# A change to a kernel

A Trainium2 kernel in Tile for eight cores. Each change is traced through the code before it is run; then its result is given, and at the end why.

## The inputs

From the reference program:

~~~python
D_MODEL = 1024
BATCH = 1
SEQ = 128
DEPTH = 2
DEC_BATCH = 1
DEC_SEQ = 256
PAST_LEN = 128
GRID_W = 64
N_MIXERS = 2
N_ATTN_LAYERS = (DEPTH + 1) // 2
N_FOURIER_LAYERS = DEPTH // 2
N_HEADS = 8
HEAD_DIM = 64
V_DIM = 2 * HEAD_DIM
Q_WIDTH = N_HEADS * 2 * HEAD_DIM
K_WIDTH = N_HEADS * 2 * HEAD_DIM
V_WIDTH = N_HEADS * V_DIM
QKV_WIDTH = Q_WIDTH + K_WIDTH + V_WIDTH
ROPE_BASE = 10000.0
Q_BLOCK = 128
N_FOURIER_GROUPS = 8
FOURIER_GROUP_DIM = D_MODEL // N_FOURIER_GROUPS
N_EXPERT_GROUPS = 4
EXPERTS_PER_GROUP = 8
N_EXPERTS = N_EXPERT_GROUPS * EXPERTS_PER_GROUP
D_EXPERT = 256
TOP_K_IN_GROUP = 2
N_MOD = 6
LN_EPS = 1e-5
DEEPNORM_ALPHA = (2.0 * DEPTH) ** 0.25
DEEPNORM_BETA = (8.0 * DEPTH) ** -0.25
kernel_name = "hybrid_diffattn_fnet_hmoe_diffusion_step"
_drawn_inputs = setup_float32
def setup_float32(seed: int = 0) -> dict:
    key = jax.random.key(0)
    ks = jax.random.split(key, 24)
    f32 = jnp.float32
    d = D_MODEL
    def nrm(k, shape, scale):
        return jax.random.normal(k, shape, f32) * scale
    return {
        "x_prompt": nrm(ks[0], (BATCH, SEQ, d), 1.0),
        "x_sample": nrm(ks[1], (DEC_BATCH, DEC_SEQ, d), 1.0),
        "cache_k": nrm(ks[2], (DEC_BATCH, N_ATTN_LAYERS, PAST_LEN, N_HEADS, 2 * HEAD_DIM), 1.0),
        "cache_v": nrm(ks[3], (DEC_BATCH, N_ATTN_LAYERS, PAST_LEN, N_HEADS, V_DIM), 1.0),
        "c": nrm(ks[4], (DEC_BATCH, d), 1.0),
        "c_ctx": nrm(ks[5], (d,), 1.0),
        "w_ada": nrm(ks[6], (DEPTH, d, N_MOD * d), d ** -0.5),
        "b_ada": nrm(ks[7], (DEPTH, N_MOD * d), 0.02),
        "ln_gain": 1.0 + nrm(ks[8], (DEPTH, 2, d), 0.02),
        "ln_bias": nrm(ks[9], (DEPTH, 2, d), 0.02),
        "w_qkv": nrm(ks[10], (N_ATTN_LAYERS, d, QKV_WIDTH), d ** -0.5),
        "w_attn_out": nrm(ks[11], (N_ATTN_LAYERS, V_WIDTH, d), V_WIDTH ** -0.5 * DEEPNORM_BETA),
        "lambda_q1": nrm(ks[12], (N_ATTN_LAYERS, HEAD_DIM), 0.1),
        "lambda_k1": nrm(ks[13], (N_ATTN_LAYERS, HEAD_DIM), 0.1),
        "lambda_q2": nrm(ks[14], (N_ATTN_LAYERS, HEAD_DIM), 0.1),
        "lambda_k2": nrm(ks[15], (N_ATTN_LAYERS, HEAD_DIM), 0.1),
        "subln_gain": 1.0 + nrm(ks[16], (N_ATTN_LAYERS, V_DIM), 0.02),
        "w_fourier_out": nrm(ks[17], (N_FOURIER_LAYERS, d, d), d ** -0.5 * DEEPNORM_BETA),
        "w_router_group": nrm(ks[18], (DEPTH, d, N_EXPERT_GROUPS), d ** -0.5),
        "w_router_expert": nrm(ks[19], (DEPTH, d, N_EXPERTS), d ** -0.5),
        "w_expert_gate": nrm(ks[20], (DEPTH, N_EXPERTS, d, D_EXPERT), d ** -0.5),
        "w_expert_up": nrm(ks[21], (DEPTH, N_EXPERTS, d, D_EXPERT), d ** -0.5),
        "w_expert_down": nrm(ks[22], (DEPTH, N_EXPERTS, D_EXPERT, d), D_EXPERT ** -0.5 * DEEPNORM_BETA),
    }
def setup_float32(seed=0):
    import zlib
    import numpy as np
    out = dict(_drawn_inputs(seed))
    spreads = {}
    factors = {'lambda_q1': 3.578, 'lambda_q2': 8.0, 'lambda_k2': 3.019, 'subln_gain': 5.857}
    for name, (base, spread) in spreads.items():
        noise = np.random.default_rng([zlib.crc32(name.encode()), seed]).standard_normal(out[name].shape)
        drawn = base * np.exp(spread * noise) if base else spread * noise
        out[name] = __import__('jax').numpy.asarray(drawn.astype(out[name].dtype))
    for name, factor in factors.items():
        out[name] = (out[name] * factor).astype(out[name].dtype)
    return out
def setup_inputs():
    return {k: jnp.asarray(v).astype(jnp.bfloat16) for k, v in setup_float32(0).items()}
~~~

## The kernel

This version passes the check below. Parts that the changes do not touch are left out, as marked.

~~~python
import math
import numpy as np
import ml_dtypes
import concourse.bass as bass
import concourse.tile as tile
from concourse import mybir
F32 = mybir.dt.float32
BF = mybir.dt.bfloat16
ALU = mybir.AluOpType
ACT = mybir.ActivationFunctionType
AX = mybir.AxisListType
G8 = [list(range(8))]
# ... lines 13 to 15 left out
LAM_INIT = 0.8 - 0.6 * math.exp(0.0)
# ... lines 17 to 19 left out
        "w_expert_gate": (None, R8, None, None),
        "w_expert_up": (None, R8, None, None),
        "w_expert_down": (None, R8, None, None),
    }
def _consts():
    b = ml_dtypes.bfloat16
    c = {}
    c["ident"] = np.eye(128).astype(b)
    rot = np.zeros((128, 128))
    cosT = np.zeros((128, 256))
    sinT = np.zeros((128, 256))
    inv = 10000.0 ** (-np.arange(16) / 16.0)
    t = np.arange(256)
    for p in range(128):
        w = p % 64
        axis, r = w // 32, w % 32
        f = r % 16
        pos = (t // 64) if axis == 0 else (t % 64)
        cosT[p] = np.cos(pos * inv[f])
        sinT[p] = np.sin(pos * inv[f])
        if r < 16:
            rot[p, p + 16] = -1.0
        else:
            rot[p, p - 16] = 1.0
    c["rotT"] = rot.T.astype(b)
    c["cs"] = np.concatenate([cosT, sinT], 1).astype(np.float32)
    i = np.arange(128)
    ang = 2 * np.pi * ((i[:, None] * i[None, :]) % 128) / 128
    c["cd"] = np.concatenate([np.cos(ang), -np.sin(ang)], 1).astype(b)
    def seq(S, n):
        k = np.arange(S)
        a = 2 * np.pi * ((k[:, None] * k[None, :]) % S) / S
        sc = 1.0 / math.sqrt(S * 128.0)
        C = (np.cos(a) * sc).reshape(S, 8, 1, n)
        Sn = (np.sin(a) * sc).reshape(S, 8, 1, n)
        return np.concatenate([C, Sn], 2).reshape(S, 8 * 2 * n).astype(b)
    c["seqP"] = seq(128, 16)
    c["seqS"] = seq(256, 32).reshape(8, 2, 16, -1).transpose(0, 2, 1, 3).reshape(256, -1).copy()
    sel = np.zeros((4, 4, 128))
    for j in range(4):
        sel[j, j, :] = 1.0
    c["sel"] = sel.reshape(4, 512).astype(b)
    return c
class Stream:
    pass
def kernel(tc, ins, outs):
    nc = tc.nc
    cst = {k: nc.inline_tensor(v, name="kc_" + k) for k, v in _consts().items()}
    E = mybir.EngineType
# ... lines 69 to 109 stand in the diff
        kw = {} if bufs is None else {"bufs": bufs}
        return W.tile(shape, dt, name=name, tag=tag or name, **kw)
    def ps(tag, shape, dt=F32):
        cnt[0] += 1
        return PS.tile(shape, dt, name=f"ps{cnt[0]}", tag="ps" + tag, bufs=PSB[tag])
    def ld(shape, dt, src, name, tag=None):
        t = sb(shape, dt, name, tag)
        SY.dma_start(out=t[:], in_=src)
        return t
    streams = []
    for name, n, T_, cond in (("P", 16, 128, 0), ("S", 32, 256, 1)):
        s = Stream()
        s.name, s.n, s.T, s.cond, s.nt = name, n, T_, cond, T_ // 128
        streams.append(s)
    SP_, SS = streams
    A.preload_act_table_set("natural_log_exp_and_others")
    paced = []
    def after(d, other):
        tc.add_manual_dep(d.ins, other.ins.name, mybir.DependencyInfo(mybir.DependencyClass.Sync, mybir.DependencyReason.DATA), reason="pace")
    def pdma(out, src):
        d = SY.dma_start(out=out, in_=src)
        if len(paced) >= PACE:
            after(d, paced[-PACE])
        paced.append(d)
        return d
    crow = sb([16, 128], BF, "crow")
    SY.dma_start(out=crow[0:8, :], in_=ins["c_ctx"][:].rearrange("(k p) -> k p", p=128))
# ... lines 137 to 143 stand in the diff
        l, m0, m1 = GRP[ix]
        w = (m1 - m0) * 128
        t = sb([128, 8, w], BF, f"wada{ix}", tag=("wada0", "wada", "wf")[ix])
        kn = 8 if w == 256 else 4
        for k0 in range(0, 8, kn):
            pdma(t[:, k0:k0 + kn, :],
                 ins["w_ada"][l, k0 * 128:(k0 + kn) * 128, bass.ds(pid * w + m0 * 1024, w)].rearrange("(k p) c -> p k c", p=128))
        wada[ix] = t
    ld_ada(0)
# ... lines 153 to 158 stand in the diff
    ld_qkv(0)
    epst = sb([128, 1], F32, "epst")
    V.memset(epst[:], EPS)
    ones = sb([128, 128], BF, "ones")
    V.memset(ones[:], 1.0 / 1024)
    one1 = sb([1, 128], BF, "one1")
    V.memset(one1[:], 1.0)
    def rsqrt(out, v, scale=1.0):
        A.activation(out, v, ACT.Ln, bias=epst[0:v.shape[0], :], scale=scale)
        A.activation(out, out, ACT.Exp, scale=-0.5)
    def gather(out_ap, in_ap, pat, stream, kind="repeat", sizes=None):
        phys = out_ap.to_physical() if isinstance(out_ap, bass.MultiPartitionAP) else out_ap
        with tc.collective(replica_groups=G8, shared_outs=[phys], sems=1, stream=stream) as cc:
# ... lines 172 to 177 stand in the diff
    V.tensor_scalar(sg[:], sg[:], 1.0, None, ALU.add)
    V.reciprocal(sg[:], sg[:])
    V.tensor_tensor(sg[:], crow[:], sg[:], ALU.mult)
    V.tensor_copy(sch[:, 0, :], sg[:])
    V.tensor_tensor(sch[:, 1, :], sg[:], sch[:, 0, :], ALU.subtract)
    pt = ps("S", [128, 2, 16], BF)
    for a in range(2):
        T.transpose(pt[:, a, :], sch[:, a, :], ident[0:16, 0:16])
    scT = sb([128, 2, 2, 8], BF, "scT")
    V.tensor_copy(scT[:].rearrange("p a c k -> p (a c k)"), pt[:].rearrange("p a c -> p (a c)"))
    bT = sb([128, 2, 6, 8], F32, "bT")
    mod = {}
    def ada_mm(ix, tag):
        l, m0, m1 = GRP[ix]
        nl = m1 - m0
        pm = ps(tag, [128, nl, 2, 2])
        for i in range(nl):
            for k in range(8):
                T.matmul(pm[:, i, :, :], lhsT=wada[ix][:, k, i * 128:(i + 1) * 128], rhs=scT[:, :, :, k], start=(k == 0), stop=(k == 7))
        mine = sb([128, nl, 2], F32, f"adam{ix}")
        part = sb([128, nl, 2], F32, f"adap{ix}")
# ... lines 199 to 205 stand in the diff
        l, m0, m1 = GRP[ix]
        nl = m1 - m0
        allm = mod[("all", ix)]
        d = sb([128, 2, nl, 8], F32, f"mod{ix}")
        V.tensor_tensor(
            d[:].rearrange("p c m k -> p c (m k)"), allm[:].rearrange("p r i c -> p c (r i)"),
            bT[:, l, m0:m1, :].rearrange("p m k -> p (m k)").unsqueeze(1).to_broadcast([128, 2, nl * 8]), ALU.add)
        for m in range(m0, m1):
            if m in (1, 4):
                V.tensor_scalar(d[:, :, m - m0, :], d[:, :, m - m0, :], 1.0, None, ALU.add)
            mod[(l, m)] = d[:, :, m - m0, :]
    for s in streams:
        s.xnT = sb([128, 8, s.T], BF, "xnT" + s.name, tag="fH" + s.name)
        s.hT = sb([128, 8, s.T], BF, "hT" + s.name, tag="act" + s.name)
        s.xn = []
    def lnx_stats(s, t):
        st = sb([128, 2, 6], F32, f"bst{s.name}{t}")
        for h in range(2):
            V.bn_stats(st[:, h, :], s.x[:, t, h * 512:(h + 1) * 512])
        mv = sb([128, 2], F32, f"bmv{s.name}{t}")
        V.bn_aggr(mv[:], st[:])
        rs = sb([128, 2], F32, f"brs{s.name}{t}")
        rsqrt(rs[:, 0:1], mv[:, 1:2])
# ... lines 229 to 245 stand in the diff
    cs = ld([128, 2, 256], F32, cst["cs"][:, :].rearrange("p (a t) -> p a t", a=2), "cs")
    rotT = ld([128, 128], BF, cst["rotT"][:, :], "rotT")
# ... lines 248 to 256 stand in the diff
    SY.dma_start(out=rows1[64:65, :], in_=ins["subln_gain"][:, :])
    for s, nm in ((SP_, "x_prompt"), (SS, "x_sample")):
        s.xo = sb([s.n, 1024], BF, "xo" + s.name, tag="fhr" + s.name)
        SY.dma_start(out=s.xo[:], in_=ins[nm][0, bass.ds(pid * s.n, s.n), :])
    ld_ada(1)
    wo = sb([128, 8, 1024], BF, "wo")
    for h0 in range(0, 8, 2):
        pdma(wo[:, h0:h0 + 2, :], ins["w_attn_out"][0, h0 * 128:(h0 + 2) * 128, :].rearrange("(h p) d -> p h d", p=128))
    sel = ld([4, 4, 128], BF, cst["sel"][:, :].rearrange("k (j m) -> k j m", j=4), "sel")
    wrb = sb([128, 2, 8, 36], BF, "wrb")
    for l in range(2):
        SY.dma_start(out=wrb[:, l, :, 0:4], in_=ins["w_router_group"][l, :, :].rearrange("(k p) c -> p k c", p=128))
        SY.dma_start(out=wrb[:, l, :, 4:36], in_=ins["w_router_expert"][l, :, :].rearrange("(k p) c -> p k c", p=128))
    wr = sb([128, 2, 8, 36], F32, "wr")
    wg, wu, wd = [], [], []
    def ld_exp(l):
        wg.append(sb([128, 4, 8, 256], BF, f"wg{l}"))
        wu.append(sb([128, 4, 8, 256], BF, f"wu{l}", tag="wo" if l else "wu0"))
        wd.append(sb([128, 4, 2, 1024], BF, f"wd{l}", tag="wada" if l else None))
        for e in range(4):
            pdma(wg[l][:, e, :, :], ins["w_expert_gate"][l, e, :, :].rearrange("(k p) f -> p k f", p=128))
            pdma(wu[l][:, e, :, :], ins["w_expert_up"][l, e, :, :].rearrange("(k p) f -> p k f", p=128))
        if l == 0:
            ld_ada(2)
# ... lines 281 to 298 stand in the diff
    def bias(l, i):
        o = 32 + (l * 2 + i) * 8
        return gb[:, o:o + 8]
    def modul_x(s):
        for k in range(8):
            sc, sh = mod[(0, 1)][:, s.cond, k:k + 1], mod[(0, 0)][:, s.cond, k:k + 1]
            if k % 4 < 2:
                V.tensor_scalar(s.hT[:, k, :], s.xnT[:, k, :], sc, sh, ALU.mult, ALU.add)
            elif k % 4 == 2:
# ... lines 308 to 329 stand in the diff
    def own(s, tag):
        pt = ps(tag, [128, 8, s.n], BF)
        for k in range(8):
            T.transpose(pt[:, k, :], s.xo[:, k * 128:(k + 1) * 128], ident[0:s.n, 0:s.n])
        s.res = sb([128, 8, s.n], F32, "res" + s.name)
        A.copy(s.res[:], pt[:])
    def attn_tile(s, t, tag, on_t):
        nk = s.nk
        mx = sb([128, 2], F32, f"mx{s.name}{t}")
        sm = sb([128, 2], F32, f"sm{s.name}{t}")
        ex = sb([128, 2, nk], BF, f"ex{s.name}{t}", tag=("zb", "t")[t] + s.name)
        pp = []
        for j in range(2):
# ... lines 343 to 353 stand in the diff
        p0 = sb([128, nk], F32, f"p0{s.name}{t}", tag=("z", "h")[t] + s.name)
# ... lines 355 to 380 stand in the diff
        nk = s.nk = s.T if s is SP_ else s.T + 128
# ... lines 382 to 399 stand in the diff
            A.copy(s.kT[:, T_:], pt[:])
            raw = sb([128, 2, T_], BF, "rawqk")
            A.activation(raw[:, 0, :], pq[0][:], ACT.Copy, scale=0.125)
            V.tensor_copy(raw[:, 1, :], pq[1][:])
            t12 = sb([128, 2, 2, T_], F32, "rp", tag="wada0")
            t1, t2 = t12[:, 0, :, :], t12[:, 1, :, :]
            V.scalar_tensor_tensor(t1[:, 0, :], pq[0][:], 0.125, cs[:, 0, :], ALU.mult, ALU.mult)
            V.tensor_tensor(t1[:, 1, :], pq[1][:], cs[:, 0, :], ALU.mult)
            pr = ps(tg, [128, 2, T_])
            T.matmul(pr[:], lhsT=rotT[:], rhs=raw[:], start=True, stop=True)
# ... lines 410 to 416 stand in the diff
            p = ps("M", [128, 3 - lo, 128])
            for m in range(lo, 3):
                for k in range(8):
                    T.matmul(p[:, m - lo, :], lhsT=s.hT[:, k, t * 128:(t + 1) * 128], rhs=wqk_v[m][:, k, :], start=(k == 0), stop=(k == 7))
            if s is SP_:
                V.tensor_copy(s.v[:, 0, :], p[:, 1, :])
# ... lines 423 to 447 stand in the diff
            pdma(t[:, h0:h0 + 2, :], ins["w_fourier_out"][0, h0 * 128:(h0 + 2) * 128, :].rearrange("(h p) d -> p h d", p=128))
        cd = ld([128, 2, 128], BF, cst["cd"][:, :].rearrange("p (a t) -> p a t", a=2), "cd")
        SP_.seq = sb([128, 1, 32], BF, "seqP")
        SY.dma_start(out=SP_.seq[:, 0, :], in_=cst["seqP"][:, bass.ds(pid * 32, 32)])
        SS.seq = sb([128, 2, 64], BF, "seqS")
        SY.dma_start(out=SS.seq[:], in_=cst["seqS"][:, bass.ds(pid * 64, 64)].rearrange("(p t) c -> p t c", p=128))
        return t, cd
    def send_kv():
        kvall = sb([128, 2, 8, 128], BF, "kvall", tag="fHS")
        for i in range(2):
            gather(kvall[:, i, :, :], kvout[:, i, :], "R p f -> S p R f", "m")
        for i in range(2):
            SY.dma_start(out=outs[2 + i][0, 0, :, :, :], in_=kvall[:, i, :, :])
    def bn(ap, s):
        return ap.unsqueeze(2).to_broadcast([128, 8, s.n])
    def bk(ap, s, m=8):
        return ap.unsqueeze(1).to_broadcast([128, m, s.n])
    def norm(s, z, gn, bs, tagx, outs_):
        n = s.n
# ... lines 467 to 504 stand in the diff
        if yout is None:
            y = sb([128, 8, s.n], F32, "y" + s.name + tagx, tag="y" + s.name)
            s.res = y
            yout = y[:]
        yield from norm(s, z, gain(l, i), bias(l, i), tagx + "a", [(V, yout)])
    def modulate(s, l, i, tagx, outs_):
        sh, sc = mod[(l, 0 if i == 0 else 3)][:, s.cond, :], mod[(l, 1 if i == 0 else 4)][:, s.cond, :]
        yield from norm(s, s.res, sc, sh, tagx + "b", outs_)
    def proj(s, w, act, out):
        p = ps(s.name, [128, 8, s.n])
        for k in range(8):
# ... lines 516 to 522 stand in the diff
        tg = f"{s.name}{l}"
        hh = sb([128, 8, n], BF, "hh" + s.name)
        h = sb([128, 8, n], F32, "h" + tg, tag="h" + s.name)
        yield from modulate(s, l, 1, f"{l}1", [(V, hh[:]), (V, h[:])])
        s.hall = sb([128, 8, 8, n], BF, "hall" + s.name)
        gather(s.hall[:], hh[:], "R p k f -> S p R k f", s.name)
# ... lines 529 to 542 stand in the diff
        lef = lem[:].rearrange("p g e -> p (g e)")
# ... lines 544 to 567 stand in the diff
        cwb = sb([128, 4, T_], BF, "cwb" + tg)
        act = sb([128, 8, T_], BF, "act" + tg)
        mm = T_ / 256 * 1.05
        held = []
        def mul_cw(j, f, p1):
            V.tensor_tensor(act[:, j * 2 + f, :], p1[:], cwb[:, j, :], ALU.mult)
        for j in range(4):
            for f in range(2):
                p = ps("M", [128, 2, T_])
# ... lines 577 to 583 stand in the diff
                A.activation(th[:], th[:], ACT.Ln, bias=1.0)
                A.activation(th[:], th[:], ACT.Exp, scale=-1.0)
                V.tensor_tensor(p1[:], p[:, 0, :], th[:], ALU.mult)
                V.tensor_tensor(p1[:], p1[:], p[:, 1, :], ALU.mult)
                held.append((j, f, p1))
                if (j, f) == (1, 0):
                    for jj in range(4):
                        pc = ps(s.name, [128, T_])
                        T.matmul(pc[:], lhsT=sel[:, jj, :], rhs=s.cwa[:], start=True, stop=True)
                        (A.copy if jj % 2 else V.tensor_copy)(cwb[:, jj, :], pc[:])
                if (j, f) >= (1, 0):
                    for h_ in held:
                        mul_cw(*h_)
                    held.clear()
        for half in range(2):
            yT = sb([128, 8, 4, n], BF, f"yT{half}" + tg)
            for k in range(4):
                p = ps("M", [128, 8, n])
                for jf in range(8):
                    T.matmul(p[:], lhsT=wd[l][:, jf // 2, jf % 2, (half * 4 + k) * 128:(half * 4 + k + 1) * 128], rhs=act[:, jf, :], start=(jf == 0), stop=(jf == 7))
                if k % 2:
# ... lines 605 to 611 stand in the diff
                pz = ps(s.name, [128, 4, n])
# ... lines 613 to 620 stand in the diff
            for k in range(4):
                T.transpose(p[:, k, :], src[:, half * 4 + k, :], ident[:])
            o = dst[:, half * 512:(half + 1) * 512]
            if half:
                A.copy(o, p[:].rearrange("n k d -> n (k d)"))
            else:
                V.tensor_copy(o, p[:].rearrange("n k d -> n (k d)"))
    def fourier(s, out):
        n = s.n
        tg = s.name
        hb = sb([128, 8, n], BF, "fhb" + tg, tag="hh" + tg)
# ... lines 632 to 644 stand in the diff
            p = ps(s.name, [128, half, 2 * n])
            for k in range(half):
                for t in range(s.nt):
                    T.matmul(p[:, k, :], lhsT=H[:, t, (k0 + k) * 128:(k0 + k + 1) * 128], rhs=s.seq[:, t, :], start=(t == 0), stop=(t == s.nt - 1))
            if k0:
# ... lines 650 to 664 stand in the diff
        r = []
# ... lines 666 to 672 stand in the diff
        r = []
# ... lines 674 to 687 stand in the diff
            SY.dma_start(out=o[0, :, :], in_=fin[:, 0, :])
        else:
            gather(fin[:], yrow[:], "R (f t) d -> S (R t) f d", s.name, sizes={"f": 2})
            ov = o[0, :, :].rearrange("(r f t) d -> f r t d", f=2, t=16)
            for f in range(2):
                SY.dma_start(out=ov[f], in_=fin[:, f, :])
    def stream_P():
        yield from attention(SP_)
        yield from rest(SP_, outs[0])
    def stream_S():
        yield from attention(SS)
# ... lines 699 to 717 stand in the diff
~~~

## The check

Each version is built for the chip and then run in the instruction-level simulator with its race detector on. The run must end, and the outputs must be finite and agree with the reference within bounds. A version can fail by a data race, a semaphore race, a deadlock, NaN or inf, wrong values, a read of memory that it has not written, or a refusal by the build. The simulator fills memory that was never written with NaN and refuses most reads of bytes that still belong to an earlier tile. Tile gives a tile its slot at its first write; tiles of one tag take their slots in the order in which the code first writes them, while other ready work may be reordered; a deadlock over slots is found when the kernel is built.

## Change 1, to the kernel above

~~~diff
--- before.py
+++ after.py
@@ -69,41 +69,88 @@
     with tc.sbuf_pool(name="wp", bufs=1) as W, tc.psum_pool(name="pp", bufs=1) as PS:
         with tc.manual_schedule(engines={E.PE, E.Activation, E.DVE, E.Pool}):
             build(tc, nc, ins, outs, cst, W, PS)
-def merge(gens):
-    pe = 0.0
-    state = []
-    for t0, g in gens:
-        state.append([t0, g, 0.0])
-    def prime(s):
+class Clock:
+    def __init__(self):
+        self.eng = {}
+        self.rdy = {}
+        self.end = 0.0
+    @staticmethod
+    def aps(a, kw):
+        return [x for x in list(a) + list(kw.values()) if hasattr(x, "tensor") and hasattr(x, "shape")]
+    def op(self, eng, cost, outs_, ins_, lat=0.13):
+        start = self.eng.get(eng, 0.0)
+        for x in ins_:
+            start = max(start, self.rdy.get(x.tensor.name, 0.0) + lat)
+        end = start + cost
+        self.eng[eng] = end
+        for x in outs_:
+            self.rdy[x.tensor.name] = max(self.rdy.get(x.tensor.name, 0.0), end)
+        self.end = end
+        return end
+    def when(self, t):
+        return self.rdy.get(t[:].tensor.name, 0.0)
+def free(ap):
+    n = 1
+    for d in ap.shape[1:]:
+        n *= int(d)
+    return n
+class Eng:
+    def __init__(self, real, name, clk):
+        self.real, self.name, self.clk = real, name, clk
+    def __getattr__(self, op):
+        f = getattr(self.real, op)
+        def call(*a, **kw):
+            res = f(*a, **kw)
+            ap = Clock.aps(a, kw)
+            if ap:
+                o = ap[0]
+                n = free(o)
+                ins_ = ap[1:]
+                if self.name == "PE":
+                    n = free(kw["rhs"]) if "rhs" in kw else free(a[1])
+                    c = max(0.027, n * 0.00045)
+                    if "rhs" in kw and kw["rhs"].dtype == F32:
+                        c *= 4
+                elif self.name == "DVE":
+                    n = max(n, free(ins_[0])) if ins_ else n
+                    fast = op in ("tensor_copy", "tensor_scalar") and o.dtype == BF
+                    c = 0.07 + n * (0.00055 if fast else 0.00104)
+                elif self.name == "ACT":
+                    n = max(n, free(ins_[0])) if ins_ else n
+                    c = 0.09 + n * 0.0009
+                else:
+                    c = 0.1 + n * 0.002
+                outs_ = [o] + ([kw["accum_out"]] if "accum_out" in kw else [])
+                self.clk.op(self.name, c, outs_, ins_)
+            return res
+        return call
+def when_next(clk, r):
+    if r == "pe":
+        return clk.eng.get("PE", 0.0)
+    return clk.end if r is None else r
+def merge(clk, gens):
+    state = [[t, g] for t, g in gens]
+    while state:
+        s = min(state, key=lambda q: q[0])
+        yield s[0]
         try:
-            r = next(s[1])
+            s[0] = when_next(clk, next(s[1]))
         except StopIteration:
             state.remove(s)
-            return
-        if isinstance(r, tuple):
-            s[2] = r[1]
-        else:
-            s[0] += r
-            s[2] = 0.0
-    for s in list(state):
-        prime(s)
-    while state:
-        s = min(state, key=lambda q: max(q[0], pe) if q[2] else q[0])
-        if s[2]:
-            pe = max(s[0], pe) + s[2]
-            s[0] = pe
-        prime(s)
-def both(*gens):
-    gens = list(gens)
-    while gens:
-        for g in list(gens):
-            try:
-                r = next(g)
-                yield (r if isinstance(r, tuple) else r / len(gens))
-            except StopIteration:
-                gens.remove(g)
 def build(tc, nc, ins, outs, cst, W, PS):
-    V, A, P_, T, SY = nc.vector, nc.scalar, nc.gpsimd, nc.tensor, nc.sync
+    clk = Clock()
+    V, A, P_, T = (Eng(e, n, clk) for e, n in ((nc.vector, "DVE"), (nc.scalar, "ACT"), (nc.gpsimd, "POOL"), (nc.tensor, "PE")))
+    class SYq:
+        @staticmethod
+        def dma_start(out, in_):
+            d = nc.sync.dma_start(out=out, in_=in_)
+            if hasattr(out, "tensor") and out.tensor.name not in dram:
+                n = int(out.shape[0]) * free(out) * (4 if out.dtype == F32 else 2)
+                q = clk.eng["DMA"] = max(clk.eng.get("DMA", 0.0), 1.0) + n / 330e3 * (2 if int(out.shape[-1]) < 256 else 1)
+                clk.rdy[out.tensor.name] = q + 1.6
+            return d
+    dram = {o.tensor.name if hasattr(o, "tensor") else o.name for o in outs}
+    SY = SYq
     PSB = {"P": 2, "S": 3, "M": 3}
     cnt = [0]
     def sb(shape, dt, name, tag=None, bufs=None):
@@ -137,7 +184,7 @@
     SY.dma_start(out=crow[8:16, :], in_=ins["c"][0, :].rearrange("(k p) -> k p", p=128))
     ident = ld([128, 128], BF, cst["ident"][:, :], "ident")
     SP_.x = ld([128, 1, 1024], BF, ins["x_prompt"][0, :, :].rearrange("(t p) d -> p t d", p=128), "xP", "hallP")
-    pid = SY.partition_id()
+    pid = nc.sync.partition_id()
     GRP = [(0, 0, 2), (0, 2, 6), (1, 0, 6)]
     wada = [None] * 3
     def ld_ada(ix):
@@ -153,6 +200,9 @@
     SS.x = ld([128, 2, 1024], BF, ins["x_sample"][0, :, :].rearrange("(t p) d -> p t d", p=128), "xS", "hallS")
     rows2 = sb([96, 128], BF, "rows2")
     SY.dma_start(out=rows2[:], in_=ins["b_ada"][:, :].rearrange("l (m p) -> (l m) p", p=128))
+    lam4 = sb([1, 4, 64], BF, "lam4")
+    for i, nm in enumerate(("lambda_q1", "lambda_k1", "lambda_q2", "lambda_k2")):
+        SY.dma_start(out=lam4[:, i, :], in_=ins[nm][:, :])
     wqk_v = [sb([128, 8, 128], BF, f"wqkv{m}", tag=("cwbS", "yT0S", "yT1S")[m]) for m in range(3)]
     def ld_qkv(m):
         return SY.dma_start(out=wqk_v[m][:], in_=ins["w_qkv"][0, :, bass.ds(pid * 128 + m * 1024, 128)].rearrange("(k p) c -> p k c", p=128))
@@ -172,6 +222,11 @@
             (recv,) = cc.sems
             inc = cc.remote_dma_broadcast_einops(out_ap, in_ap, remote_sem=recv, sizes=sizes, **{kind: pat})
             cc.wait_inc(recv, inc, acquire=[phys])
+        src, dst = in_ap.tensor.name, out_ap.tensor.name
+        n = int(out_ap.shape[0]) * free(out_ap) * (4 if in_ap.dtype == F32 else 2)
+        q = clk.eng["DMA"] = max(clk.eng.get("DMA", 0.0), clk.rdy.get(src, 0.0) + 0.7) + n / 330e3 + 0.05
+        clk.rdy[dst] = max(clk.rdy.get(dst, 0.0), q + 1.9)
+        return clk.rdy[dst]
     sg = sb([16, 128], F32, "sg")
     A.activation(sg[:], crow[:], ACT.Exp, scale=-1.0)
     sch = sb([16, 2, 128], BF, "sch")
@@ -199,7 +254,7 @@
         V.tensor_copy(part[:], pm[:, :, 0, :])
         s_last = V.tensor_tensor(mine[:], part[:], pm[:, :, 1, :], ALU.add)
         allm = sb([128, 8, nl, 2], F32, f"adaa{ix}")
-        gather(allm[:], mine[:], "R p a c -> S p R a c", "m")
+        mod[("t", ix)] = gather(allm[:], mine[:], "R p a c -> S p R a c", "m")
         mod[("all", ix)] = allm
         return s_last
     def ada_fin(ix):
@@ -229,17 +284,36 @@
         V.scalar_tensor_tensor(rs[:, 1:2], mv[:, 0:1], -1.0, rs[:, 0:1], ALU.mult, ALU.mult)
         return rs
     def lnx_apply(s, t, rs, tag):
-        xn = sb([128, 1024], BF, f"xn{s.name}{t}", tag="fhrS" if s is SP_ else f"yr{t}S")
+        xn = sb([128, 1024], BF, f"xn{s.name}{t}", tag="xnP" if s is SP_ else f"yr{t}S")
         pt = ps(tag, [128, 8, 128], BF)
         for h in range(2):
-            A.activation(xn[:, h * 512:(h + 1) * 512], s.x[:, t, h * 512:(h + 1) * 512], ACT.Identity, bias=rs[:, 1:2], scale=rs[:, 0:1])
+            if h:
+                A.activation(xn[:, h * 512:(h + 1) * 512], s.x[:, t, h * 512:(h + 1) * 512], ACT.Identity, bias=rs[:, 1:2], scale=rs[:, 0:1])
+            else:
+                V.tensor_scalar(xn[:, 0:512], s.x[:, t, 0:512], rs[:, 0:1], rs[:, 1:2], ALU.mult, ALU.add)
             for k in range(h * 4, h * 4 + 4):
                 T.transpose(pt[:, k, :], xn[:, k * 128:(k + 1) * 128], ident[:])
-        o = s.xnT[:, :, t * 128:(t + 1) * 128]
-        V.tensor_copy(o[:, 0:4, :], pt[:, 0:4, :])
-        A.copy(o[:, 4:8, :], pt[:, 4:8, :])
-    rsP = lnx_stats(SP_, 0)
-    lnx_apply(SP_, 0, rsP, "P")
+        def fin():
+            o = s.xnT[:, :, t * 128:(t + 1) * 128]
+            V.tensor_copy(o[:, 0:4, :], pt[:, 0:4, :])
+            A.copy(o[:, 4:8, :], pt[:, 4:8, :])
+        return fin
+    def lambda_():
+        lp = sb([1, 2, 64], F32, "lp")
+        V.tensor_tensor(lp[:], lam4[:, 0::2, :], lam4[:, 1::2, :], ALU.mult)
+        ls = sb([1, 2], F32, "ls")
+        V.tensor_reduce(ls[:], lp[:], AX.X, ALU.add)
+        le = sb([1, 2], F32, "le")
+        A.activation(le[:], ls[:], ACT.Exp)
+        lneg = sb([1, 1], F32, "lneg")
+        V.scalar_tensor_tensor(lneg[:], le[:, 1:2], -LAM_INIT, le[:, 0:1], ALU.add, ALU.subtract)
+        lsp = sb([1, 2], BF, "lsp")
+        V.tensor_copy(lsp[:, 0:1], lneg[:])
+        V.tensor_tensor(lsp[:, 1:2], lneg[:], lsp[:, 0:1], ALU.subtract)
+        pl = ps("M", [128, 2])
+        T.matmul(pl[:], lhsT=one1[:], rhs=lsp[:], start=True, stop=True)
+        V.tensor_reduce(nlam[:], pl[:], AX.X, ALU.add)
+    rs0 = lnx_stats(SP_, 0)
     gate = ada_mm(0, "M")
     for m in (1, 2):
         after(ld_qkv(m), gate)
@@ -248,9 +322,6 @@
     ckv = sb([128, 2, 128], BF, "ckv")
     SY.dma_start(out=ckv[:, 0, :], in_=ins["cache_k"][0, 0, :, bass.ds(pid, 1), :].rearrange("t h d -> t (h d)"))
     SY.dma_start(out=ckv[:, 1, :], in_=ins["cache_v"][0, 0, :, bass.ds(pid, 1), :].rearrange("t h d -> t (h d)"))
-    lam4 = sb([1, 4, 64], BF, "lam4")
-    for i, nm in enumerate(("lambda_q1", "lambda_k1", "lambda_q2", "lambda_k2")):
-        SY.dma_start(out=lam4[:, i, :], in_=ins[nm][:, :])
     rows1 = sb([72, 128], BF, "rows1")
     SY.dma_start(out=rows1[0:32, :], in_=ins["ln_gain"][:, :, :].rearrange("l i (k p) -> (l i k) p", p=128))
     SY.dma_start(out=rows1[32:64, :], in_=ins["ln_bias"][:, :, :].rearrange("l i (k p) -> (l i k) p", p=128))
@@ -281,18 +352,23 @@
         for e in range(4):
             pdma(wd[l][:, e, :, :], ins["w_expert_down"][l, e, :, :].rearrange("(k p) f -> p k f", p=128))
     ld_exp(0)
-    rsS = [lnx_stats(SS, 0)]
-    lnx_apply(SS, 0, rsS[0], "S")
-    rsS.append(lnx_stats(SS, 1))
-    lnx_apply(SS, 1, rsS[1], "S")
-    pt = ps("P", [128, 96], BF)
-    T.transpose(pt[:], rows2[:], ident[0:96, 0:96])
-    V.tensor_copy(bT[:], pt[:].rearrange("p (l m k) -> p l m k", l=2, m=6))
-    ada_fin(0)
     kvout = sb([128, 2, 128], BF, "kvout")
     nlam = sb([128, 1], F32, "nlam")
     gb = sb([128, 65], F32, "gb")
     subg = sb([128, 1], F32, "subg")
+    f0 = lnx_apply(SP_, 0, rs0, "P")
+    lambda_()
+    rs1 = lnx_stats(SS, 0)
+    f0()
+    f1 = lnx_apply(SS, 0, rs1, "S")
+    rs2 = lnx_stats(SS, 1)
+    f1()
+    pt = ps("P", [128, 96], BF)
+    T.transpose(pt[:], rows2[:], ident[0:96, 0:96])
+    V.tensor_copy(bT[:], pt[:].rearrange("p (l m k) -> p l m k", l=2, m=6))
+    f2 = lnx_apply(SS, 1, rs2, "S")
+    f2()
+    ada_fin(0)
     def gain(l, i):
         o = (l * 2 + i) * 8
         return gb[:, o:o + 8]
@@ -308,22 +384,8 @@
                 P_.tensor_scalar(s.hT[:, k, :], s.xnT[:, k, :], sc, sh, ALU.mult, ALU.add)
             else:
                 A.activation(s.hT[:, k, :], s.xnT[:, k, :], ACT.Identity, bias=sh, scale=sc)
-    def small():
-        lp = sb([1, 2, 64], F32, "lp")
-        V.tensor_tensor(lp[:], lam4[:, 0::2, :], lam4[:, 1::2, :], ALU.mult)
-        ls = sb([1, 2], F32, "ls")
-        V.tensor_reduce(ls[:], lp[:], AX.X, ALU.add)
-        le = sb([1, 2], F32, "le")
-        A.activation(le[:], ls[:], ACT.Exp)
-        lneg = sb([1, 1], F32, "lneg")
-        V.scalar_tensor_tensor(lneg[:], le[:, 1:2], -LAM_INIT, le[:, 0:1], ALU.add, ALU.subtract)
-        lsp = sb([1, 2], BF, "lsp")
-        V.tensor_copy(lsp[:, 0:1], lneg[:])
-        V.tensor_tensor(lsp[:, 1:2], lneg[:], lsp[:, 0:1], ALU.subtract)
-        pl = ps("M", [128, 2])
-        T.matmul(pl[:], lhsT=one1[:], rhs=lsp[:], start=True, stop=True)
-        V.tensor_reduce(nlam[:], pl[:], AX.X, ALU.add)
-        pt = ps("M", [128, 65], BF)
+    def small_gb():
+        pt = ps("P", [128, 65], BF)
         T.transpose(pt[:], rows1[0:65, :], ident[0:65, 0:65])
         V.tensor_copy(gb[:], pt[:])
         V.tensor_scalar(subg[:], gb[:, 64:65], 1.0 - LAM_INIT, None, ALU.mult)
@@ -343,11 +405,11 @@
             p = ps(tag, [128, nk])
             T.matmul(p[:], lhsT=s.qT[j * 64:(j + 1) * 64, t * 128:(t + 1) * 128], rhs=s.kT[j * 64:(j + 1) * 64, :], start=True, stop=True)
             pp.append(p)
-        yield 0.3
+        yield
         for j in range(2):
             V.tensor_reduce(mx[:, j:j + 1], pp[j][:], AX.X, ALU.max, negate=True)
             A.activation(ex[:, j, :], pp[j][:], ACT.Exp, bias=mx[:, j:j + 1], accum_out=sm[:, j:j + 1])
-            yield 0.7
+            yield
         rc = sb([128, 2], F32, f"rc{s.name}{t}")
         V.reciprocal(rc[:], sm[:])
         V.tensor_tensor(rc[:, 1:2], rc[:, 1:2], nlam[:], ALU.mult)
@@ -355,26 +417,26 @@
         A.activation(p0[:], ex[:, 0, :], ACT.Copy, scale=rc[:, 0:1])
         pd = sb([128, nk], BF, f"pd{s.name}{t}", tag=("y" + s.name, None)[t])
         V.scalar_tensor_tensor(pd[:], ex[:, 1, :], rc[:, 1:2], p0[:], ALU.mult, ALU.add)
-        yield 1.3
+        yield
         ptp = ps(tag, [128, nk // 128, 128], BF)
         for b in range(nk // 128):
             T.transpose(ptp[:, b, :], pd[:, b * 128:(b + 1) * 128], ident[:])
         pdT = sb([128, nk // 128, 128], BF, f"pdT{s.name}{t}")
         V.tensor_copy(pdT[:], ptp[:])
-        yield 0.8
+        yield
         po = ps(tag, [128, 128])
         for b in range(nk // 128):
             T.matmul(po[:], lhsT=pdT[:, b, :], rhs=s.vs[b], start=(b == 0), stop=(b == nk // 128 - 1))
         sq = sb([128, 128], F32, f"sq{s.name}{t}")
         ss = sb([128, 1], F32, f"ss{s.name}{t}")
         A.activation(sq[:], po[:], ACT.Square, accum_out=ss[:])
-        yield 0.7
+        yield
         rs = sb([128, 1], F32, f"ors{s.name}{t}")
         rsqrt(rs[:], ss[:], 1.0 / 128)
         on = sb([128, 128], BF, f"on{s.name}{t}")
         V.tensor_scalar(on[:], po[:], rs[:], None, ALU.mult)
         on_t[t] = on
-        yield 0.9
+        yield
     def attention(s):
         T_ = s.T
         tg = s.name
@@ -382,18 +444,17 @@
         s.kT = sb([128, nk], BF, "kT" + s.name)
         s.qT = sb([128, T_], BF, "qT" + s.name)
         modul_x(s)
-        yield 1.5
+        yield
         pq = []
         for m in range(2):
             p = ps(tg, [128, T_])
             for k in range(8):
                 T.matmul(p[:], lhsT=wqk_v[m][:, k, :], rhs=s.hT[:, k, :], start=(k == 0), stop=(k == 7))
             pq.append(p)
-            yield 0.5
+            yield
         if s is SP_:
             A.activation(s.qT[:], pq[0][:], ACT.Copy, scale=0.125)
             V.tensor_copy(s.kT[:, 0:T_], pq[1][:])
-            small()
         else:
             pt = ps("M", [128, 128], BF)
             T.transpose(pt[:], ckv[:, 0, :], ident[:])
@@ -410,7 +471,7 @@
             V.tensor_tensor(t2, pr[:], cs[:, 1, :].unsqueeze(1).to_broadcast([128, 2, T_]), ALU.mult)
             V.tensor_tensor(s.kT[:, 0:T_], t1[:, 1, :], t2[:, 1, :], ALU.add)
             V.tensor_tensor(s.qT[:], t1[:, 0, :], t2[:, 0, :], ALU.add)
-        yield 0.4
+        yield
         s.v = sb([128, nk // 128, 128], BF, "v" + s.name)
         for t in range(s.nt):
             lo = 1 if s is SP_ else 2
@@ -423,25 +484,28 @@
                 A.copy(kvout[:], p[:])
             else:
                 A.copy(s.v[:, t, :], p[:, 0, :])
-            yield 0.1
+            yield
         s.vs = [s.v[:, t, :] for t in range(s.nt)]
         if s is SS:
             s.vs.append(ckv[:, 1, :])
-            yield 1.5
+            yield
         oT = sb([128, 8, s.n], BF, "oT" + s.name)
         on_t = {}
         if s is SP_:
             yield from attn_tile(s, 0, "P", on_t)
         else:
-            yield from both(attn_tile(s, 0, "S", on_t), attn_tile(s, 1, "M", on_t))
+            yield from merge(clk, [(clk.end, attn_tile(s, 0, "S", on_t)), (clk.end, attn_tile(s, 1, "M", on_t))])
+        if s is SP_:
+            small_gb()
         po_t = ps(tg, [128, s.nt, 128], BF)
         for t in range(s.nt):
             T.transpose(po_t[:, t, :], on_t[t][:], ident[:])
         A.activation(oT[:].rearrange("p s n -> p (s n)"), po_t[:].rearrange("p t q -> p (t q)"), ACT.Copy, scale=subg[:])
         s.oall = sb([128, 8, s.n], BF, "oall" + s.name)
         gather(s.oall[:], oT[:], "R p S f -> S p R f", s.name, kind="rearrange")
+        yield
         own(s, tg)
-        yield 2.8
+        yield clk.when(s.oall)
     def later_loads():
         t = sb([128, 8, 1024], BF, "wf")
         for h0 in range(0, 8, 2):
@@ -467,38 +531,39 @@
         zb = sb([128, 8, 2, n], BF, "zb" + s.name + tagx, tag="zb" + s.name)
         V.tensor_copy(zb[:, :, 0, :], z[:])
         A.activation(zb[:, :, 1, :], z[:], ACT.Square)
-        yield 0.5
+        yield
         p = ps(s.name, [128, 2, n])
         for k in range(8):
             T.matmul(p[:], lhsT=ones[:], rhs=zb[:, k, :, :], start=(k == 0), stop=(k == 7))
-        yield 0.4
+        yield
         st = sb([128, 2, n], F32, "st" + s.name + tagx, tag="st" + s.name, bufs=2)
         t = sb([128, 8, n], F32, "t" + s.name + tagx, tag="t" + s.name)
         A.activation(st[:, 0, :], p[:, 0, :], ACT.Square)
-        yield 0.25
+        yield
         V.tensor_tensor(st[:, 0, :], p[:, 1, :], st[:, 0, :], ALU.subtract)
-        yield 0.25
+        yield
         rsqrt(st[:, 1, :], st[:, 0, :])
         V.tensor_tensor(t[:], z[:], bk(p[:, 0, :], s), ALU.subtract)
         V.tensor_tensor(t[:], t[:], bn(gn, s), ALU.mult)
-        yield 0.7
+        yield
         V.tensor_tensor(t[:], t[:], bk(st[:, 1, :], s), ALU.mult)
-        yield 0.3
+        yield
         for eng, o in outs_:
             eng.tensor_tensor(o, t[:], bn(bs, s), ALU.add)
-        yield 0.4
+        yield
     def zpart(s, l, i, z, pout, k0, k1):
         g = mod[(l, 2 if i == 0 else 5)][:, s.cond, k0:k1]
         V.tensor_tensor(z[:, k0:k1, :], pout, g.unsqueeze(2).to_broadcast([128, k1 - k0, s.n]), ALU.mult)
-        yield 0.3
+        yield
         V.scalar_tensor_tensor(z[:, k0:k1, :], s.res[:, k0:k1, :], ALPHA, z[:, k0:k1, :], ALU.mult, ALU.add)
-        yield 0.3
+        yield
     def postnorm(s, l, i, pout, tagx, yout=None):
         z = sb([128, 8, s.n], F32, "z" + s.name + tagx, tag="z" + s.name)
         if isinstance(pout, list):
             for h in range(2):
-                pz = pout[h]()
-                yield 0.5
+                yield pout[h][1]
+                pz = pout[h][0]()
+                yield
                 yield from zpart(s, l, i, z, pz[:], h * 4, h * 4 + 4)
         else:
             yield from zpart(s, l, i, z, pout, 0, 8)
@@ -516,7 +581,7 @@
             for h in range(8):
                 T.matmul(p[:, k, :], lhsT=w[:, h, k * 128:(k + 1) * 128], rhs=act[:, h, :], start=(h == 0), stop=(h == 7))
             if k % 2:
-                yield ("pe", 0.45)
+                yield "pe"
         out.append(p)
     def moe_front(s, l):
         n = s.n
@@ -529,14 +594,14 @@
         p = ps(s.name, [n, 36])
         for k in range(8):
             T.matmul(p[:], lhsT=h[:, k, :], rhs=wr[:, l, k, :], start=(k == 0), stop=(k == 7))
-        yield 0.9
+        yield
         sm = sb([n, 16], F32, "rsm" + tg)
         V.tensor_reduce(sm[:, 0:1], p[:, 0:4], AX.X, ALU.max)
         pen = sb([n, 4], F32, "pen" + tg)
         V.tensor_scalar(pen[:], p[:, 0:4], sm[:, 0:1], -1e30, ALU.is_lt, ALU.mult)
         lem = sb([n, 4, 8], F32, "lem" + tg)
         V.tensor_tensor(lem[:], p[:, 4:36].rearrange("p (g e) -> p g e", g=4), pen[:].unsqueeze(2).to_broadcast([n, 4, 8]), ALU.add)
-        yield 0.6
+        yield
         V.tensor_scalar(sm[:, 1:2], sm[:, 0:1], -1.0, None, ALU.mult)
         ge = sb([n, 4], F32, "ge" + tg)
         A.activation(ge[:], p[:, 0:4], ACT.Exp, bias=sm[:, 1:2], accum_out=sm[:, 2:3])
@@ -544,24 +609,24 @@
         m8 = sb([n, 8], F32, "m8" + tg)
         V.max(m8[:], lef)
         V.tensor_scalar(sm[:, 3:4], m8[:, 0:1], -1.0, None, ALU.mult)
-        yield 0.5
+        yield
         A.activation(sm[:, 4:5], m8[:, 1:2], ACT.Exp, bias=sm[:, 3:4])
         ee = sb([n, 32], F32, "ee" + tg)
         A.activation(ee[:], lef, ACT.Exp, bias=sm[:, 3:4])
         V.scalar_tensor_tensor(sm[:, 5:6], sm[:, 4:5], 1.0, sm[:, 2:3], ALU.add, ALU.mult)
         V.reciprocal(sm[:, 6:7], sm[:, 5:6])
-        yield 0.6
+        yield
         V.tensor_scalar(ee[:], ee[:], sm[:, 6:7], None, ALU.mult)
         cw = sb([n, 32], BF, "cw" + tg)
         V.scalar_tensor_tensor(cw[:], lef, m8[:, 1:2], ee[:], ALU.is_ge, ALU.mult)
-        yield 0.4
+        yield
         pt = ps(s.name, [32, n], BF)
         T.transpose(pt[:], cw[:], ident[0:n, 0:n])
         cwT = sb([32, n], BF, "cwT" + tg)
         V.tensor_copy(cwT[:], pt[:])
         s.cwa = sb([4, 8, n], BF, "cwa" + s.name)
         gather(s.cwa[:], cwT[:], "R (S e) t -> S e R t", s.name + "c", kind="rearrange")
-        yield 0.5
+        yield
     def moe_experts(s, l, out):
         n, T_ = s.n, s.T
         tg = s.name
@@ -577,7 +642,7 @@
                 for a, w in ((0, wg[l]), (1, wu[l])):
                     for k in range(8):
                         T.matmul(p[:, a, :], lhsT=w[:, j, k, f * 128:(f + 1) * 128], rhs=s.hall[:, :, k, :], start=(k == 0), stop=(k == 7))
-                    yield ("pe", mm)
+                    yield "pe"
                 th = sb([128, T_], F32, "moth", tag="moth" + tg, bufs=2)
                 p1 = sb([128, T_], F32, "mop1", tag="mop1" + tg, bufs=4)
                 A.activation(th[:], p[:, 0, :], ACT.Exp, scale=-1.0)
@@ -605,7 +670,7 @@
                     A.copy(yT[:, :, k, :], p[:])
                 else:
                     V.tensor_copy(yT[:, :, k, :], p[:])
-                yield ("pe", mm)
+                yield "pe"
             yr = sb([128, 8, 4, n], BF, f"yr{half}" + tg)
             gather(yr[:], yT[:], "R p S k f -> S p R k f", s.name + "ab"[half], kind="rearrange")
             def pz_(yr=yr):
@@ -613,8 +678,7 @@
                 for r in range(8):
                     T.matmul(pz[:], lhsT=ident[:], rhs=yr[:, r, :, :], start=(r == 0), stop=(r == 7))
                 return pz
-            out.append(pz_)
-        yield 2.5 if n == 16 else 3.0
+            out.append((pz_, clk.when(yr)))
     def to_rows(s, src, dst, n):
         for half in range(2):
             p = ps(s.name, [n, 4, 128], BF)
@@ -632,13 +696,13 @@
         yield from modulate(s, 1, 0, "10", [(V, hb[:])])
         hr = sb([n, 1024], BF, "fhr" + tg)
         to_rows(s, hb, hr, n)
-        yield 1.0
+        yield
         H = sb([128, s.nt, 1024], BF, "fH" + tg)
         if s.nt == 1:
             gather(H[:, 0, :], hr[:], "R t d -> S (R t) d", s.name)
         else:
             gather(H[:], hr[:], "R (f t) d -> S (R t) f d", s.name, sizes={"f": 2})
-        yield 3.0 if n == 16 else 3.8
+        yield clk.when(H)
         pq = sb([128, 8, 2 * n], BF, "fpq" + tg)
         half = 8 if n == 16 else 4
         for k0 in range(0, 8, half):
@@ -650,15 +714,15 @@
                 A.copy(pq[:, k0:k0 + half, :], p[:])
             else:
                 V.tensor_copy(pq[:, k0:k0 + half, :], p[:])
-            yield 0.5
-        yield 0.4
+            yield
+        yield
         p = ps(s.name, [128, 8, n])
         for k in range(8):
             for a in range(2):
                 T.matmul(p[:, k, :], lhsT=cd[:, a, :], rhs=pq[:, k, a * n:(a + 1) * n], start=(a == 0), stop=(a == 1))
         f = sb([128, 8, n], BF, "ff" + tg)
         V.tensor_copy(f[:], p[:])
-        yield 0.9
+        yield
         yield from proj(s, wf, f, out)
     def rest(s, o):
         n = s.n
@@ -666,7 +730,7 @@
         yield from proj(s, wo, s.oall, r)
         yield from postnorm(s, 0, 0, r[0][:], "00")
         yield from moe_front(s, 0)
-        yield 2.2
+        yield clk.when(s.hall)
         r = []
         yield from moe_experts(s, 0, r)
         yield from postnorm(s, 0, 1, r, "01")
@@ -674,14 +738,14 @@
         yield from fourier(s, r)
         yield from postnorm(s, 1, 0, r[0][:], "10")
         yield from moe_front(s, 1)
-        yield 2.2
+        yield clk.when(s.hall)
         r = []
         yield from moe_experts(s, 1, r)
         yb = sb([128, 8, n], BF, "yb" + s.name)
         yield from postnorm(s, 1, 1, r, "11", yout=yb[:])
         yrow = sb([n, 1024], BF, "yrow" + s.name, tag="fhr" + s.name)
         to_rows(s, yb, yrow, n)
-        yield 1.0
+        yield
         fin = sb([128, s.nt, 1024], BF, "fin" + s.name, tag="fH" + s.name)
         if s.nt == 1:
             gather(fin[:, 0, :], yrow[:], "R t d -> S (R t) d", s.name)
@@ -699,19 +763,19 @@
         yield from rest(SS, outs[1])
     def side():
         nonlocal wf, cd
-        P_.tensor_copy(wr[:], wrb[:])
+        yield clk.when(wada[1])
         ada_mm(1, "M")
-        yield 3.0
+        yield mod[("t", 1)]
         ada_fin(1)
-        yield 12.0
+        yield clk.when(wrb)
+        V.tensor_copy(wr[:], wrb[:])
+        yield clk.when(wada[2])
         ada_mm(2, "M")
-        yield 4.0
+        yield mod[("t", 2)]
         ada_fin(2)
         wf, cd = later_loads()
-        yield 2.0
+        ld_exp(1)
         send_kv()
-        yield 1.0
-        ld_exp(1)
-        yield 0.1
     wf = cd = None
-    merge([(0.0, stream_P()), (1.0, stream_S()), (6.0, side())])
+    for _ in merge(clk, [(clk.end, stream_P()), (clk.end, stream_S()), (clk.end, side())]):
+        pass
~~~

### Trace

1. Hunks in order.
 - `Clock`, `Eng`, `merge`: a host-side time model now orders code emission; `SYq` wraps `nc.sync`, and `both` goes.
 - `pid = nc.sync.partition_id()`.
 - `lam4` loads move earlier.
 - `gather` returns a modelled arrival; `mod[("t", ix)]` holds it.
 - `lnx_apply`: tag `fhrS` becomes `xnP`; half 0 goes to `V.tensor_scalar`; evacuation is deferred to `fin`.
 - `small` splits into `lambda_` (PSUM M) and `small_gb` (PSUM P, after P's attention tile).
 - The prelude is reordered; yields become times.
 - `out.append((pz_, clk.when(yr)))` and its consumer.
 - `side`: `wr` cast moves Pool to DVE; `ld_exp(1)` precedes `send_kv`.

2. Wrapper legality. `Eng.call` makes the real call first, then does accounting. `V.memset(epst[:], EPS)` gives one AP and `ins_ = []`; `if ins_ else n` covers it. `preload_act_table_set` has no AP, so `if ap` skips it. A transpose has no `rhs`, so `free(a[1])` is its data. `after(ld_qkv(m), gate)` needs instruction handles: `SYq.dma_start` returns `d`, `call` returns `res`. `SYq` has no `partition_id`, and that call now goes to `nc.sync`. Uses in lines left out are not visible.

3. New operand: `V.tensor_scalar(xn[:, 0:512], s.x[...], rs[:, 0:1], rs[:, 1:2], ALU.mult, ALU.add)`. Two pointer scalars must share a dtype, as the Trainium skill states on VectorE scalars; both are columns of F32 `rs`. All operands are SBUF from partition 0. The arithmetic x·rstd + (−mean·rstd) equals the ACT half. `wr` from `wrb` is a bf16 to F32 SBUF copy, legal on DVE.

4. Names. `lambda_` reads `lam4`, `one1` and `nlam`; `kvout`, `nlam`, `gb`, `subg` are allocated just above `f0 = ...`, and the call follows. `nlam` is then written before any `attn_tile`.

5. Is `subg` read before it is written? S reads it in `A.activation(oT..., scale=subg[:])`, while its only writer now sits in P's generator after `attn_tile`. If S reached that line first, it would read unwritten bytes. P and S start with equal `clk.end`; `min` picks P first.
 - P to `small_gb`: `modul_x` with T=128, two projections, one V tile, one attention tile with nk=128.
 - S: T=256, the same projections at twice the width, rope ops, two V tiles, two tiles with nk=384 through nested `merge`.
 Each tile has a serial scores, exp, transpose, PV, rsqrt chain, and S's scores, exp, transpose and PV steps cost more on the same in-order modelled engines. P's exp costs about 0.09+128·0.0009=0.21; S's costs 0.44, four times instead of two. P gets there microseconds ahead. The `gb` gains are read later still, in `postnorm`.

6. Nested merge: `yield s[0]` hands the inner time to the outer merge, which resumes at that time. `when_next` maps None to `clk.end`, "pe" to the PE time, else the float. A finished generator is removed; the loops end.

7. Is `mod[(0, 2)]` present when P's `zpart` looks it up? A missing key would end the build. It comes from `ada_fin(1)` in `side`. The prelude queues all loads through `ld_exp(0)`, so the modelled DMA clock stands near 12 MB/0.33 MB per µs, around 39. Every later gather returns at least about 41. P resumes at `clk.when(s.oall)`, about 41. `side` asks first for `wada[1]`, roughly 17, long before, so `ada_mm(1)` is emitted during attention or just after. Its gather is 128·8·4·2·4=32 KiB, 0.1 + 0.05 behind the previous one. Even if it comes after both oall gathers, it lands within about half a µs of P's resume. P then has four "pe" yields in `proj`, 64 matmuls at 0.027, so about 1.7 µs, before `zpart`. `ada_fin(1)` gets its turn inside those.

8. `wr`: after `ada_fin(1)`, `clk.when(wrb)` is already past, so the copy is emitted next, before P has passed `postnorm` and `modulate` to the router matmul.

9. `wf`, `cd`, layer 1 mods: `wada[2]` at about 33 is also past, so `ada_mm(2)` follows at once. Its reply is about 45; then `ada_fin(2)` and `later_loads` run. P must still finish a norm, the router, a `hall` gather and both expert halves, whose yields lie beyond. So `wf` is set before `fourier`, and `wg[1]` exists before layer 1.

10. `ld_exp(1)` writes `wu1` in tag `wo`. S's `proj` may still be emitting near 45. If the last `wo` reads come after that DMA in code, does the slot cycle? The write waits for the release of `wo`, which depends on all of its accessors. Those reads need `wo` and `oall`, neither produced by anything behind `wu1`. Sync is outside the `manual_schedule` set. `wd1` follows `wada1` in tag `wada`, whose reads are in `ada_mm(1)`, earlier. `wf` follows `wada2`, read in `ada_mm(2)`, earlier. No cycle.

11. `kvall` in tag `fHS` follows `xnTS`, read by `modul_x(SS)`, and precedes `H`. Its output DMAs may queue behind `ld_exp(1)` loads, which need only `wo`, `wada` and pacing; nothing there waits on `H`. The "m" gathers keep the order ada0, ada1, ada2, k, v. P and S keep their own per-stream order.

12. PSUM slots. M has 3: attention tile 1 holds two score tiles across yields; V tiles and `ada_mm` take one and emit their readers in the same stretch. During experts, P and S hold one each across "pe", leaving a third. S attention ends well before P's experts, given the 41 floor in step 7. P has 2: `small_gb` comes after the score, `ptp` and `po` readers, then `po_t`. In the prelude the P `pt` is evacuated by `f0()` before the `rows2` use; the S ones by `f1()` and `f2()`. `own` now follows a yield but still uses its stream's tag after `po_t` is read.

13. Collisions: `ps` tiles live at the same time hold separate slots, and same-bank accesses of two engines within one tile are ordered by Tile. Half 0 and half 1 of `xn` write disjoint columns.

14. Space: `xnP` adds 1024·2=2048 bytes per partition; `fhrS` keeps its row size through `xoS`. The large weight slots come to about 7·16 KiB, and the visible rest leaves room, but the full total cannot be formed with lines left out.

15. Weighing: no certain fault. The riskiest new access is S's read of `subg`, closed by P's shorter path to `small_gb()` under `min(state, key=lambda q: q[0])`. Next is the host-side lookup of `mod[(0, 2)]`, closed by `yield "pe"` in `proj`. Remaining doubt lies in modelled times and unseen space. The forecast is a pass.

Verdict before the run: it passes the check (chance of passing: 76 in 100).

### Result

The version passed the check.

## Why change 1 passed

A near version deadlocked:

~~~text
concourse.bass_interp.DeadlockException: Deadlock detected!
Tile xnP0_242 (needed by I-249, InstActivation from kernel.py::103) is waiting for a slot of tag 'fhrS' of pool 'wp' (bufs=1); all of that tag's slots are held by xoS_202.
Tile wf_833 (needed by I-834, InstDMACopy from kernel.py::146) is waiting for a slot of tag 'wf' (without tag= or offset=, a tile's tag is its name) of pool 'wp' (bufs=1); all of that tag's slots are held by wada2_231.
If the tiles on a line above must be live at the same time, raise bufs= for their tag or give some of them another tag.
[cut]
~~~

From that version to this one (the hunks that bear on the fault; 5 others are left out):

~~~diff
--- before.py
+++ after.py
@@ -285,5 +285,5 @@
         return rs
     def lnx_apply(s, t, rs, tag):
-        xn = sb([128, 1024], BF, f"xn{s.name}{t}", tag="fhrS" if s is SP_ else f"yr{t}S")
+        xn = sb([128, 1024], BF, f"xn{s.name}{t}", tag="xnP" if s is SP_ else f"yr{t}S")
         pt = ps(tag, [128, 8, 128], BF)
         for h in range(2):
~~~

The risky place is where the P normalisation's scratch tile takes its slot. Change 1 moves `lnx_apply(SP_, ...)` from before the `s.xo` loads to after `ld_exp(0)`. The loop `s.xo = sb([s.n, 1024], BF, "xo" + s.name, tag="fhr" + s.name)` therefore writes `xoS` into tag `fhrS` first, and the tag has bufs=1. `xoS` is read only by `own(SS)`, after S's attention.

The near version still gave `xnP0` the tag `fhrS`. Its writer, I-249, waited for `xoS_202`; the transposes that free `xoS` come later in code on PE, one of the engines under `manual_schedule`, behind the transposes of `xnP0` itself. That closes the cycle. The message names this pair. Its second line, `wf_833` behind `wada2_231`, is likely downstream: `ada_mm(2)`, which reads `wada2`, is also PE work behind the same block.

Here `tag="xnP" if s is SP_` gives the tile a slot of its own. In the original kernel sharing `fhrS` was safe because `lnx_apply(SP_, 0, rsP, "P")` stood before the `xo` loads, so `xnP0` was written, read and freed first.

The deciding rule, from the check's text and the message: tiles of one tag take slots in the code order of their first writes.

On a chip. No chip run of this version is shown, and a pass in the simulator leaves that open.

The trace in hindsight. The forecast was right, but the decisive hazard was never stated: step 14 treats `xnP` only as 2048 more bytes, and step 10 walks `wo`, `wada` and `wf` without asking who holds `fhrS`. Step 7 is false: "12 MB" and "around 39". The printed loads, doubled where the last dimension is under 256, come to about 14.9 MB, so the modelled DMA clock is at least 46 and the floor "at least about 41" is at least 48; the first `gather`, which waits for `mine`, adds about one more. Step 9 is false: "`wada[2]` at about 33" is at least 41, and "about 45" is past 52, because the `mine` of `ada_mm(2)` stands on the DVE clock behind `ada_fin(1)` and the `wr` copy. Steps 10 and 12 reuse the false times ("near 45", "the 41 floor"). The order those steps argue survives. The pass settles the doubts on `subg`, `mod[(0, 2)]` and slots for this build. Space in step 14 rested partly on left-out lines.

To carry over. When a block is moved past other first writes in a pool with bufs=1, list for each tile it writes which tile of the same tag now takes the slot first, and check that this tile's last reader does not sit behind the moved block.
